# A change to a kernel

A Trainium2 kernel in Tile for eight cores. Each change is traced through the code before it is run; then its result is given, and at the end why.

## The inputs

From the reference program:

~~~python
D_MODEL = 1024
BATCH = 1
SEQ = 512
DEPTH = 2
GRID_W = 64
CTX_LEN = 256
N_EVEN = (DEPTH + 1) // 2
N_ODD = DEPTH // 2
EPS = 1e-6
CHUNK = 128
D_A = D_MODEL
A_GROUPS = 8
A_GROUP_DIM = D_A // A_GROUPS
D_B = D_MODEL
HYENA_ORDER = 2
SHORT_CONV = 3
FILTER_EMB = 33
FILTER_BANDS = (FILTER_EMB - 1) // 2
FILTER_HIDDEN = 64
DECAY_TARGET = 1e-2
FAST_DECAY_PCT = 0.3
SLOW_DECAY_PCT = 1.5
MIN_DECAY = math.log(DECAY_TARGET) / SLOW_DECAY_PCT
MAX_DECAY = math.log(DECAY_TARGET) / FAST_DECAY_PCT
D_IN_EVEN = 2 * D_A + (HYENA_ORDER + 1) * D_B
HEAD_DIM = 128
N_HEADS = D_MODEL // HEAD_DIM
N_KV_HEADS = 2
GQA_GROUP = N_HEADS // N_KV_HEADS
Q_BLOCK = 128
ROPE_THETA = 10000.0
D_QKV = (N_HEADS + 2 * N_KV_HEADS) * HEAD_DIM
D_FF = ((8 * D_MODEL + 3 * 256 - 1) // (3 * 256)) * 256
kernel_name = 'hybrid_gmlp_hyena_gqa_prefix_dit'
_first_inputs = setup_float32
_narrow_inputs = setup_float32
~~~

The reference program's inputs, by name, type and shape, before any split over the cores:

~~~text
x: bfloat16 [1, 512, 1024]
c: bfloat16 [1, 1024]
ctx: bfloat16 [1, 256, 1024]
c_ctx: bfloat16 [1024]
mod_w: bfloat16 [2, 1024, 6144]
mod_b: bfloat16 [2, 6144]
norm1_g: bfloat16 [2, 1024]
norm2_g: bfloat16 [2, 1024]
ffn_w_gu: bfloat16 [2, 1024, 5632]
ffn_w_down: bfloat16 [2, 2816, 1024]
even_w_in: bfloat16 [1, 1024, 5120]
gmlp_ln_g: bfloat16 [1, 1024]
gmlp_ln_b: bfloat16 [1, 1024]
gmlp_w_s: bfloat16 [1, 8, 128, 128]
gmlp_b_s: bfloat16 [1, 8, 128]
hyena_conv_w: bfloat16 [1, 3, 3072]
hyena_conv_b: bfloat16 [1, 3072]
hyena_f_w1: bfloat16 [1, 33, 64]
hyena_f_b1: bfloat16 [1, 64]
hyena_f_w2: bfloat16 [1, 64, 64]
hyena_f_b2: bfloat16 [1, 64]
hyena_f_w3: bfloat16 [1, 64, 4096]
hyena_freq: bfloat16 [1, 2, 64]
hyena_skip: bfloat16 [1, 2, 1024]
even_w_out: bfloat16 [1, 2048, 1024]
attn_w_qkv: bfloat16 [1, 1024, 1536]
attn_q_g: bfloat16 [1, 128]
attn_k_g: bfloat16 [1, 128]
attn_w_o: bfloat16 [1, 1024, 1024]
final_g: bfloat16 [1024]
~~~

## The kernel

This version passes the check below. Parts that the changes do not touch are left out, as marked.

~~~python
import contextlib
import math
import numpy as np
import concourse.bass as bass
from concourse import mybir
from concourse.replica_groups import get_cc_xor_peer_info
from concourse.libnrt import PhysicalAddress, get_dma_mask_from_physical, logical_to_physical_core_id
F32 = mybir.dt.float32
BF16 = mybir.dt.bfloat16
F16 = mybir.dt.float16
I32 = mybir.dt.int32
ACTF = mybir.ActivationFunctionType
OP = mybir.AluOpType
AX = mybir.AxisListType
ALL = ("core_a", "core_b", "hbm")
GROUPS = [list(range(8))]
NL, NCX = 512, 256
NT = NL + NCX
FF = 2816
FH = FF // 2
NM = FH // 128
MAGIC = 12582912.0
def input_shard_spec():
    return {
        "gmlp_ln_g": (None, ALL),
# ... lines 26 to 81 left out
def kernel(tc, ins, outs):
# ... lines 83 to 89 left out
    V, S, G, T, SP = nc.vector, nc.scalar, nc.gpsimd, nc.tensor, nc.sync
    with contextlib.ExitStack() as st:
        wp = st.enter_context(tc.sbuf_pool(name="wts", bufs=1))
        hys = st.enter_context(contextlib.ExitStack())
        hx = hys.enter_context(tc.sbuf_pool(name="hx", bufs=1))
        hy = hys.enter_context(tc.sbuf_pool(name="hy", bufs=1))
# ... lines 96 to 101 left out
        def tpp(shape, dt=BF16, name="tpp"):
            return ptile(shape, dt, "tp", 2, name)
# ... lines 104 to 108 left out
        def ld(event, out, in_):
            d = SP.dma_start(out=out, in_=in_)
            if event is not None:
                after(d, event)
        pid = SP.partition_id()
        misc = wp.tile([128, 384], F16, name="misc")
# ... lines 115 to 120 left out
        S.dma_start(out=misc[:], in_=misc_d[:, :])
        S.dma_start(out=Rc[8:16, :], in_=ins["c_ctx"].rearrange("(k p) -> k p", p=128))
# ... lines 123 to 126 left out
        S.dma_start(out=Rv1[12:28, :], in_=ins["norm1_g"].rearrange("l (k p) -> (l k) p", p=128))
        mwv = ins["mod_w"].rearrange("l (k p) n -> l p k n", p=128)
        modwa = hy.tile([128, 8, 256], BF16, tag="M12", name="modwa")
        gate, up, dn = [], [], []
        modwb = wp.tile([128, 8, 512], BF16, tag="gu0", name="modwb")
# ... lines 132 to 136 left out
        G.memset(w3p[:], 0.0)
        dec = hx.tile([128, 6, 128], F16, name="dec")
# ... lines 139 to 142 left out
        S.dma_start(out=zf[:].rearrange("p a b -> p (a b)"), in_=zf_d[:, :])
        S.dma_start(out=w1t[:], in_=ins["hyena_f_w1"][0])
        S.dma_start(out=Rf[0:1, 0:64], in_=ins["hyena_f_b1"][:, :])
        for h in range(2):
            G.dma_start(out=w2b[64 * h : 64 * h + 64, :], in_=ins["hyena_f_w2"][0])
        G.dma_start(out=Rf[1:2, 0:64], in_=ins["hyena_f_b2"][:, :])
        G.dma_start(out=Rf[2:4, 0:64], in_=ins["hyena_freq"][0])
# ... lines 150 to 152 left out
        def load_win(ev, *which):
            for i in which:
                ld(ev, win[:, :, i], wiv[:, :, slots[i], bass.ds(pid * 128, 128)])
# ... lines 156 to 158 left out
        def ldrow(event, key, n, src):
            w = 0 if key in ("cw", "cb", "sk") else 1
# ... lines 161 to 163 left out
            ld(event, (Rv2, Rv3)[w][a : a + n, :], src)
# ... lines 165 to 167 left out
        ldrow(None, "sk", 2, ins["hyena_skip"][0])
# ... lines 169 to 177 left out
        dft = hy.tile([128, 4 * 512 * 2 + 4 * 256 * 2 + 512 + 256], F16, tag="A12", name="dft")
# ... lines 179 to 184 left out
        wsn = hy.tile([128, 128], BF16, name="wsn")
        bsb = hy.tile([128, 128], BF16, name="bsb")
        guv = ins["ffn_w_gu"].rearrange("l (k p) (g f) -> l p k g f", p=128, g=2)
        hb_id = pid % 2
        def load_gu(l, g, t, event, h0=0, h1=4):
            for h in range(h0, h1):
                ld(event, t[:, 2 * h : 2 * h + 2], guv[l, :, 2 * h : 2 * h + 2, g, bass.ds(hb_id * FH, FH)])
        def load_dn(l, t, event, k0=0, k1=NM):
            v = ins["ffn_w_down"][l].rearrange("(k p) n -> p k n", p=128)
            ld(event, t[:, k0:k1], v[:, k0:k1])
        ident = misc[:, 0:128]
        swap = misc[:, 128:256]
        identb = wp.tile([128, 128], BF16, name="identb")
        V.tensor_copy(identb[:], ident)
# ... lines 199 to 207 left out
        def warm(func, dep):
            S.activation(dummy[:, 0:1], dep, func, scale=0.0)
        def nrsqrt(dst, src, scale, eps, shape, its=2):
            a = tp.tile(shape, F32, tag="nra", name="nra")
            t = tp.tile(shape, F32, tag="nrt", name="nrt")
            V.tensor_scalar(a[:], src, scale, eps, OP.mult, OP.add)
            V.tensor_scalar(dst.bitcast(I32), a[:].bitcast(I32), 1, None, OP.logical_shift_right)
            V.tensor_scalar(dst.bitcast(I32), dst.bitcast(I32), -1, 0x5F3759DF, OP.mult, OP.add)
            for _ in range(its):
                V.tensor_tensor(t[:], dst, dst, OP.mult)
                V.scalar_tensor_tensor(t[:], t[:], -0.5, a[:], OP.mult, OP.mult)
                V.scalar_tensor_tensor(dst, t[:], 1.5, dst, OP.add, OP.mult)
        def warm_pe(n):
            p = tpp([128, 384], F32, name="warm")
            for _ in range(n):
# ... lines 223 to 225 left out
        def vec(key, i=0, n=1):
            w, a = RV[key]
            return (vecs1, vecs2, vecs3)[w - 1][:, a + i : a + i + n]
        modT = {}
        NRM = {}
        def mod_mm(l, part, mT=None):
            n, key = ((2, "modba"), (4, "modbb"))[part]
            w = modw[l][part]
            mp = smp([128, n, 4], name=f"mp{l}{part}")
            for q in range(n):
                for k in range(8):
                    T.matmul(mp[:, q], lhsT=w[:, k, 128 * q : 128 * q + 128], rhs=cm[:, k], start=(k == 0), stop=(k == 7))
            ml = wp.tile([128, n, 2], F32, name=f"ml{l}{part}")
            b = vec(key, n * l, n).unsqueeze(2).to_broadcast([128, n, 2])
            mh = wp.tile([128, n, 2], F32, name=f"mh{l}{part}")
            V.tensor_tensor(mh[:], mp[:, :, 0:2], b, OP.add)
            modT["trig"] = V.tensor_tensor(ml[:], mp[:, :, 2:4], mh[:], OP.add)
            mT = mT if mT is not None else wp.tile([128, 8, 2 * n], F32, name=f"modT{l}{part}")
            modT[l, part] = mT[:].rearrange("p r (a c) -> p (r a) c", c=2)
            return mT, ml
        def mod_send(cc, sem, mT, ml):
            return cc.remote_dma_broadcast_einops(
                mT[:], ml[:].rearrange("p a b -> p (a b)"), remote_sem=sem, repeat="R p f -> S p R f"
            )
        def md(l, j, n=1):
            return modT[l, 0][:, j : j + n] if j < 16 else modT[l, 1][:, j - 16 : j - 16 + n]
        def mod_gain(l, which):
            key, jsh, jsc = (("n1", 0, 8), ("n2", 24, 32))[which]
            gg = wp.tile([128, 2, 8, 2], F32, name=f"gs{l}{which}")
            nb = vec(key, 8 * l, 8).unsqueeze(2).to_broadcast([128, 8, 2])
            got = V.scalar_tensor_tensor(gg[:, 0], md(l, jsc, 8), 1.0, nb, OP.add, OP.mult)
            V.tensor_copy(gg[:, 1], md(l, jsh, 8))
            ab = wp.tile([128, 2], F32, name=f"ab{l}{which}")
            V.tensor_reduce(ab[:], gg[:].rearrange("p a k c -> p c a k"), AX.XY, OP.add, apply_absolute_value=True)
# ... lines 260 to 265 left out
            gv = gg[:].rearrange("p a k c -> p (a k) c")
            V.tensor_tensor(gv, gv, ss[:].unsqueeze(1).to_broadcast([128, 16, 2]), OP.mult)
            NRM[l, which] = (gg[:, 0], gg[:, 1], sinv, ss)
            return got
        SEG = ((0, NL), (NL, NT))
        hX = hy.tile([128, 8 * NT], F16, tag="X12", name="hX")
        hTl = hX[:, 0:4096].rearrange("p (r k t) -> p r k t", r=8, k=8)
        hTc = hX[:, 4096:6144].rearrange("p (r k t) -> p r k t", r=8, k=8)
        hT = hy.tile([128, 8, NT], F16, name="hT")
        own = hy.tile([128, 8, 64], F16, name="own")
        ownc = hy.tile([128, 8, 32], F16, name="ownc")
        wout = wp.tile([128, 16, 1024], BF16, tag="wbig", name="wout")
        wov = ins["even_w_out"].rearrange("o (k p) n -> p (o k) n", p=128)
# ... lines 279 to 281 left out
        G.memset(w1p[:], 0.0)
        G.tensor_copy(w1p[:, 0, 0:64], w1t[:])
        G.tensor_copy(w1p[:, 1, 64:128], w1t[:])
        w2f = hx.tile([128, 128], F32, name="w2f")
        G.memset(w2f[:], 0.0)
        G.tensor_copy(Rf[:, 64:128], Rf[:, 0:64])
        with tc.manual_schedule(engines={mybir.EngineType.PE, mybir.EngineType.Activation, mybir.EngineType.DVE, mybir.EngineType.SP, mybir.EngineType.Pool}):
            cT = tpp([128, 16], name="cT")
            T.transpose(cT[:], Rc[:], identb[0:16, 0:16])
            csil = wp.tile([128, 16], F32, name="csil")
            S.activation(csil[:], cT[:], ACTF.Silu)
# ... lines 293 to 297 left out
            V.tensor_tensor(clo, csv, chi, OP.subtract)
            xj = hx.tile([96, 1024], BF16, tag="hd", name="xj")
            ssx = hx.tile([96, 1], F32, name="ssx")
            S.activation(xj[:], xo[:], ACTF.Square, accum_out=ssx[:])
            rsx = hx.tile([96, 1], F32, name="rsx")
            nrsqrt(rsx[:], ssx[:], 1.0 / 1024, 1e-6, [96, 1])
            xn = hx.tile([96, 1024], F16, tag="habs", name="xn")
            V.tensor_scalar(xn[:, 0:512], xo[:, 0:512], rsx[:], None, OP.mult)
            S.activation(xn[:, 512:1024], xo[:, 512:1024], ACTF.Copy, scale=rsx[:])
            vp = tpp([128, 28], name="vp")
            T.transpose(vp[:], Rv1[:], identb[0:28, 0:28])
            xnp = tpp([128, 8, 96], F16, name="xnp")
# ... lines 310 to 315 left out
            mTa, mla = mod_mm(0, 0)
            with tc.collective(replica_groups=GROUPS, shared_outs=[hTl, hTc, mTa[:]], sems=3) as cc:
                im = mod_send(cc, cc.sems[2], mTa, mla)
                il = cc.remote_dma_broadcast_einops(
                    hX[:, 0:4096].rearrange("p (r f) -> p r f", r=8), own[:].rearrange("p k t -> p (k t)"), remote_sem=cc.sems[0], repeat="R p f -> S p R f"
                )
                ic = cc.remote_dma_broadcast_einops(
                    hX[:, 4096:6144].rearrange("p (r f) -> p r f", r=8), ownc[:].rearrange("p k t -> p (k t)"), remote_sem=cc.sems[1], repeat="R p f -> S p R f"
                )
                G.tensor_copy(w2f[0:64, 0:64], w2b[0:64, :])
                G.tensor_copy(w2f[64:128, 64:128], w2b[64:128, :])
                cc.wait_inc(cc.sems[2], im, acquire=[mTa[:]])
                cc.wait_inc(cc.sems[0], il, acquire=[hTl])
                cc.wait_inc(cc.sems[1], ic, acquire=[hTc])
            fvp = tpp([128, 4], name="fvp")
            T.transpose(fvp[:], Rf[:], identb[0:4, 0:4])
# ... lines 332 to 334 left out
            def sin_layer(dst, mms, i):
                p = mmp([128, 384], name="sinp")
                for n, (lhsT, rhs) in enumerate(mms):
                    T.matmul(p[:], lhsT=lhsT, rhs=rhs, start=(n == 0), stop=(n == len(mms) - 1))
                arg = hx.tile([128, 384], F32, tag="sarg", name="sarg")
                V.tensor_scalar(arg[:], p[:], fv[:, i : i + 1], fv[:, 2 + i : 3 + i], OP.add, OP.mult)
                kk = hx.tile([128, 384], F32, tag="skk", name="skk")
                V.tensor_scalar(kk[:], arg[:], MAGIC, None, OP.add)
                V.scalar_tensor_tensor(kk[:], kk[:], MAGIC, arg[:], OP.subtract, OP.subtract)
                S.activation(dst[:], kk[:], ACTF.Sin, scale=-6.283185)
# ... lines 345 to 347 left out
            ev = mod_gain(0, 0)
            GS0, SH0, INV0, _ = NRM[0, 0]
            load_win(ev, 4, 1)
            ld(ev, dft[:, 0:2048], dft_d[:, 0:2048])
            ld(ev, dft[:, 2048:4096], dft_d[:, 2048:4096])
            ld(ev, dft[:, 4096:], dft_d[:, 4096:])
            load_win(ev, 2, 3)
            ldrow(ev, "lng", 1, ins["gmlp_ln_g"][:, :])
            ldrow(ev, "lnb", 1, ins["gmlp_ln_b"][:, :])
            ldrow(ev, "n2", 16, ins["norm2_g"].rearrange("l (k p) -> (l k) p", p=128))
            ldrow(ev, "fg", 8, ins["final_g"].rearrange("(k p) -> k p", p=128))
            ldrow(ev, "qg", 1, ins["attn_q_g"][:, :])
            ldrow(ev, "kg", 1, ins["attn_k_g"][:, :])
            assert row == [14, 28], row
# ... lines 362 to 369 stand in the diff
                )
                S.activation(
                    hT[:, k, NL:NT].rearrange("p (r t) -> p r t", r=8), hTc[:, :, k], ACTF.Identity, scale=GS0[:, k, 1:2], bias=SH0[:, k, 1:2]
                )
            warm_pe(4)
            hid2 = hx.tile([128, 384], F16, name="hid2")
            sin_layer(hid2, [(w2f[:], hid1[:])], 1)
            vp2 = tpp([128, 14], name="vp2")
            T.transpose(vp2[:], Rv2[:], identb[0:14, 0:14])
            V.tensor_copy(vecs2[:], vp2[:])
            cwe = wp.tile([128, 9, 2], F32, name="cwe")
            V.tensor_tensor(cwe[:], vec("cw", 0, 9).unsqueeze(2).to_broadcast([128, 9, 2]), INV0[:].unsqueeze(1).to_broadcast([128, 9, 2]), OP.mult)
            hbt = hy.tile([128, 3, NT], F32, tag="M12", name="hbt")
            vb, x1, x2 = hbt[:, 0], hbt[:, 1], hbt[:, 2]
            m4 = hy.tile([128, 4, NT], F32, tag="X12", name="m4")
            x2A, zB, sg, uT = m4[:, 0], m4[:, 1], m4[:, 2], m4[:, 3]
            v16 = hx.tile([128, 3, NT], BF16, tag="v16", name="v16")
            vb16, x116, r116 = v16[:, 0], v16[:, 1], v16[:, 2]
            tT = hx.tile([128, 3, 6, 128], BF16, name="tT")
            NJ = (4, 2)
            TOFF = (0, 4)
# ... lines 391 to 394 left out
            def itab(ti, g, j, lo, n):
                if ti == 1 and j == 0:
                    return Si[:, lo : lo + n] if g == 0 else Sic[:, lo : lo + n]
                return ctab(Ct if ti == 0 else St, g, j, lo, n)
            def totok(src, i, scales=None):
                d = tT[:, i]
                p = tpp([128, 6, 128], name="ttp")
                for t in range(6):
                    T.transpose(p[:, t], src[:, 128 * t : 128 * t + 128], identb[:])
                if scales is None:
                    S.copy(d[:], p[:])
                else:
                    S.mul(d[:, 0:4], p[:, 0:4], scales[0])
                    S.mul(d[:, 4:6], p[:, 4:6], scales[1])
                return d
            def ip_mm(s, g):
                a, b = SEG[g]
                p = mmp([128, 512], name="ip")
                for k in range(8):
                    T.matmul(p[:, 0 : b - a], lhsT=win[:, k, s], rhs=hT[:, k, a:b], start=(k == 0), stop=(k == 7))
                return p
            def ip_conv(s, g, p):
                a, b = SEG[g]
                n, ht = b - a, hbt[:, s]
                S.activation(ht[:, a:b], p[:, 0:n], ACTF.Identity, bias=vec("cb", s), scale=cwe[:, 3 + s, g : g + 1])
                V.scalar_tensor_tensor(ht[:, a + 1 : b], p[:, 0 : n - 1], cwe[:, s, g : g + 1], ht[:, a + 1 : b], OP.mult, OP.add)
                V.scalar_tensor_tensor(ht[:, a : b - 1], p[:, 1:n], cwe[:, 6 + s, g : g + 1], ht[:, a : b - 1], OP.mult, OP.add)
            hd = hx.tile([128, 6, 4, 128], BF16, tag="hd", name="hd")
            habs = hx.tile([128, 6, 4, 128], BF16, tag="habs", name="habs")
            def filt(t):
                p = mmp([128, 4, 128], name="hp")
                T.matmul(p[:], lhsT=hid2[:, 128 * (t % 3) : 128 * (t % 3) + 128], rhs=w3p[:, t // 3], start=True, stop=True)
                E = V
# ... lines 428 to 463 stand in the diff
            def spectra(g):
                nj, h = NJ[g], H[g]
                for ti, (tab, src) in enumerate(((Ct, hs), (Cf, hs), (St, hdf))):
                    part = (0, 2, 1)[ti]
                    for j in range(nj if ti != 1 else 1):
                        p = mmp([128, 2, 128], name="fp")
                        for t in range(nj):
                            T.matmul(p[:].rearrange("p a c -> p (a c)"), lhsT=ctab(tab, g, t, 128 * j, 128), rhs=src[:, TOFF[g] + t], start=(t == 0), stop=(t == nj - 1))
                        if j == 0 and ti != 2:
                            V.tensor_copy(h[:, :, part, j], p[:])
                            V.tensor_scalar(h[0:1, :, part, 0], h[0:1, :, part, 0], 0.5, None, OP.mult)
                        else:
                            (V.tensor_copy if j == 3 else S.copy)(h[:, :, part, j], p[:])
                    if ti == 1:
                        G.tensor_copy(h[:, :, 2, 1:], h[:, :, 0, 1:])
            def forward(zt, g):
                nj = NJ[g]
                zb = tp.tile([128, 2, 4, 128], BF16, tag="zb", bufs=2, name="zb")
                for ti, tab in enumerate((Ct, St)):
                    p = mmp([128, 4, 128], name="zp")
                    for j in range(nj):
                        for t in range(nj):
                            w = ctab(tab, g, t, 128 * j, 128)
                            if ti == 1 and j == 0:
                                w = ctab(Sf, g, t, 0, 128)
                            T.matmul(p[:, j], lhsT=w, rhs=zt[:, TOFF[g] + t], start=(t == 0), stop=(t == nj - 1))
                    S.copy(zb[:, ti, 0:nj], p[:, 0:nj])
                return zb
            def filtered(zb, g, o):
                nj, hh = NJ[g], H[g]
                f = nj * 128
                pc = tp.tile([128, 2, 4, 128], BF16, tag="pc", name="pc")
                pq = tp.tile([128, 2, 4, 128], BF16, tag="pq", name="pq")
                for i, d in enumerate((pc, pq)):
                    z = zb[:, i, 0:nj].rearrange("p j c -> p (j c)").unsqueeze(1).to_broadcast([128, 2, f])
# ... lines 499 to 505 stand in the diff
            def inverse(y, g):
                nj = NJ[g]
                p = mmp([128, 4, 128], name="yp")
                for t in range(nj):
                    for i in range(2 * nj):
                        ti, j = divmod(i, nj)
                        T.matmul(p[:, t], lhsT=itab(ti, g, j, 128 * t, 128), rhs=y[:, ti, j], start=(i == 0), stop=(i == 2 * nj - 1))
                sl = slice(TOFF[g], TOFF[g] + nj)
                V.tensor_tensor(g1T[:, sl], p[:, 0:nj], x1T[:, sl], OP.mult)
                V.tensor_tensor(z1T[:, sl], g1T[:, sl], r1T[:, sl], OP.add)
            def uproj(g):
# ... lines 517 to 530 stand in the diff
                        for t in ts:
                            for fb in range(2):
                                T.matmul(
                                    l1p[:, g, o : o + 1],
                                    lhsT=habs[:, t, 2 * fb + o],
                                    rhs=onesb[:, 0:1],
                                    start=(t == ts[0] and fb == 0),
                                    stop=(t == ts[-1] and fb == 1),
                                )
                invT = wp.tile([128, 2, 2], F32, name="invT")
                V.reciprocal(invT[:], l1p[:])
# ... lines 542 to 595 stand in the diff
                wsp = tpp([128, 128], name="wsp")
# ... lines 597 to 616 stand in the diff
                    p = mmp([128, 4, 128], name="svp")
                    for t in range(nj):
                        T.matmul(p[:, t], lhsT=vn[:, TOFF[g] + t], rhs=wsT[:], start=True, stop=True)
                    sv = tp.tile([128, 4, 128], F32, tag="sv", name="sv")
                    V.scalar_tensor_tensor(sv[:, 0:nj], p[:, 0:nj], vec("lng"), biasT[:].unsqueeze(1).to_broadcast([128, nj, 128]), OP.mult, OP.add)
                    o0, o1, w = OWN[g]
                    G.tensor_tensor(
                        ybuf[:, 0, :, o0:o1],
                        sv[:, 0:nj].rearrange("p a b -> p (a b)").rearrange("p (s t) -> p s t", s=8),
# ... lines 626 to 632 stand in the diff
                    p = mmp([128, 512], name="y2p")
                    for i in range(2 * nj):
                        ti, j = divmod(i, nj)
                        y = (y0, y1)[g]
                        T.matmul(p[:, 0 : b - a], lhsT=y[:, ti, j], rhs=itab(ti, g, j, 0, b - a), start=(i == 0), stop=(i == 2 * nj - 1))
                    yp.append(p)
                for g, (a, b) in enumerate(SEG):
                    n = b - a
                    tz = tp.tile([128, 512], F32, tag="tz", name="tz")
                    V.tensor_tensor(tz[:, 0:n], yp[g][:, 0:n], x2A[:, a:b], OP.mult)
                    o0, o1, w = OWN[g]
                    zev = V.tensor_tensor(
                        ybuf[:, 1, :, o0:o1],
                        tz[:, 0:n].rearrange("p (s t) -> p s t", s=8),
                        zB[:, a:b].rearrange("p (s t) -> p s t", s=8),
                        OP.add,
                    )
                cc.remote_dma_broadcast_einops(yall[:, 1], ybuf[:, 1], remote_sem=cc.sems[1], rearrange="R p S f -> S p R f")
                xop = tpp([128, 8, 96], name="xop")
                for k in range(8):
# ... lines 653 to 659 stand in the diff
        hys.close()
        at = st.enter_context(tc.sbuf_pool(name="att", bufs=1, reuse_waits="tile"))
        tp = st.enter_context(tc.sbuf_pool(name="tmp2", bufs=2, reuse_waits="tile"))
        up.append(at.tile([128, 8, FH], BF16, tag="gu1", name="up0"))
        dn.append(at.tile([128, NM, 1024], BF16, tag="dn", name="dn0"))
        load_gu(0, 1, up[0], zev)
        load_dn(0, dn[0], zev, 0, 6)
        modw1 = wp.tile([128, 8, 768], BF16, tag="W12", name="modw1")
        modw.append([modw1[:, :, 0:256], modw1[:, :, 256:768]])
        wqkv = wp.tile([128, 8, 1536], BF16, tag="wbig", name="wqkv")
        wqv = ins["attn_w_qkv"].rearrange("o (k p) n -> p (o k) n", p=128)
        rope = at.tile([128, 2, 96], F32, name="rope")
        wo = at.tile([128, 8, 1024], BF16, name="wo")
        SEGS = ((0, 64, 0), (64, 96, 1))
        class Norm:
# ... lines 675 to 679 left out
            def feed(self, m0, m1):
                w, n = self.w, m1 - m0
                sq = tp.tile([128, 4, 96], BF16, tag="sq", name="sq")
                S.activation(sq[:, 0:n, 0:w], xT[:, m0:m1, 0:w], ACTF.Square)
                for m in range(m0, m1):
                    T.matmul(self.ss[:, 0:w], lhsT=onesb[:], rhs=sq[:, m - m0, 0:w], start=(m == 0), stop=(m == 7))
                for a, b, c in self.segs:
                    G.tensor_tensor(
                        self.xg[:, m0:m1, a:b], xT[:, m0:m1, a:b], self.gs[:, m0:m1, c : c + 1].to_broadcast([128, n, b - a]), OP.mult
                    )
            def rstd(self):
                w = self.w
                rs = tp.tile([128, 96], F32, tag="nrs", name="nrs")
                S.activation(rs[:, 0:w], self.ss[:, 0:w], ACTF.Sqrt, bias=epsc[:], scale=1.0 / 1024)
                V.reciprocal(rs[:, 0:w], rs[:, 0:w])
                return rs
            def finish(self, dst, nextf):
                rs, w = self.rstd(), self.w
                warm(nextf, rs[0:1, 0:1])
                for eng, k0, k1 in ((V, 0, 4), (G, 4, 8)):
# ... lines 700 to 703 left out
                    for a, b, c in self.segs:
                        eng.tensor_tensor(
                            dst[:, k0:k1, a:b], self.xg[:, k0:k1, a:b], self.sh[:, k0:k1, c : c + 1].to_broadcast([128, n, b - a]), OP.add
                        )
        def gated_add(p, m, l, j, segs):
            for a, b, c in segs:
                e = V.scalar_tensor_tensor(xT[:, m, a:b], p[:, a:b], md(l, j + m)[:, 0, c : c + 1], xT[:, m, a:b], OP.mult, OP.add)
            return e
        norm = Norm(0, 1, SEGS)
        for m in range(8):
            p = mmp([128, 96], name="op")
            for i in range(16):
                a, r = divmod(i, 8)
                T.matmul(p[:], lhsT=wout[:, a * 8 + r, 128 * m : 128 * m + 128], rhs=yall[:, a, r], start=(i == 0), stop=(i == 15))
            ev = gated_add(p, m, 0, 16, SEGS)
            norm.feed(m, m + 1)
            if m == 0:
                warm(ACTF.Sqrt, xT[0:1, 0, 0:1])
# ... lines 722 to 724 left out
        def pair_send(cc, arm, dst, src, sem):
            peer = get_cc_xor_peer_info(arm.logical, 1, node_id_4=arm.node_id_4)
            cc.remote_dma(
                dst, src, remote_sem=sem, pid=peer.peer_pid, routing_id=peer.peer_routing_id, dma_engine_mask=peer.peer_dma_mask
            )
            return bin(peer.peer_dma_mask).count("1")
        def ffn(l, segs, norm, after_add, hook):
            w = segs[-1][1]
            inv = NRM[l, 1][2]
            h2 = at.tile([128, 2, 8, w], F16, tag="h2", name=f"h2_{l}")
            norm.finish(h2[:, 0], ACTF.Silu)
            with tc.collective(replica_groups=GROUPS, shared_outs=[h2[:, 1]], sems=1, alternate_barrier_sems=True) as cc:
                for arm in tc.SwitchCoreId([mybir.EngineType.Pool], n=128):
                    n = pair_send(cc, arm, h2[:, 1], h2[:, 0], cc.sems[0])
                cc.wait_inc(cc.sems[0], n, acquire=[h2[:, 1]])
            act = at.tile([128, NM, 2, w], BF16, tag="act", name=f"act{l}")
            for mt in range(NM):
                p = mmp([128, 2, 2, w], name="gup")
                halves = ((0, 1), (1, 2)) if mt < 3 else ((0, 2),)
                for gi, wt in enumerate((gate[l], up[l])):
# ... lines 745 to 754 left out
                for a, b, c in segs:
                    S.activation(sg_[:, :, a:b], p[:, 0, :, a:b], ACTF.Silu, scale=inv[:, c : c + 1])
                    e = V.scalar_tensor_tensor(act[:, mt, :, a:b], p[:, 1, :, a:b], inv[:, c : c + 1], sg_[:, :, a:b], OP.mult, OP.mult)
                hook(mt, e)
            warm(ACTF.Sqrt, act[0:1, NM - 1, 0, 0:1])
            pb = at.tile([128, 8, w], BF16, tag="pb", name=f"pb{l}")
            rb = at.tile([128, 8, w], BF16, tag="rb", name=f"rb{l}")
            with tc.collective(replica_groups=GROUPS, shared_outs=[rb[:]], sems=2, alternate_barrier_sems=True) as cc:
                for m in range(8):
# ... lines 764 to 766 left out
                    for a, b, c in segs:
                        S.activation(pb[:, m, a:b], p[:, 1, a:b], ACTF.Copy, scale=md(l, 40 + m)[:, 0, c : c + 1])
                    gated_add(p[:, 0], m, l, 40, segs)
                for arm in tc.SwitchCoreId([mybir.EngineType.Pool], n=128):
                    for h in range(2):
                        n = pair_send(cc, arm, rb[:, 4 * h : 4 * h + 4], pb[:, 4 * h : 4 * h + 4], cc.sems[h])
                for h in range(2):
                    cc.wait_inc(cc.sems[h], n, acquire=[rb[:, 4 * h : 4 * h + 4]])
            for h in range(2):
                e = V.tensor_tensor(xT[:, 4 * h : 4 * h + 4, 0:w], xT[:, 4 * h : 4 * h + 4, 0:w], rb[:, 4 * h : 4 * h + 4], OP.add)
# ... lines 777 to 779 left out
        def hook0(mt, e):
            if mt == 0:
                load_dn(0, dn[0], e, 6, NM)
                ld(e, modw1[:, :, 0:256], mwv[1, :, :, bass.ds(pid * 256, 256)])
                ld(e, modw1[:, :, 256:768], mwv[1, :, :, bass.ds(pid * 512 + 2048, 512)])
                ld(e, rope[:].rearrange("p a b -> p (a b)"), rope_d.rearrange("r p f -> (r p) f")[bass.ds(pid * 128, 128), :])
                ld(e, wqkv[:, 0:4], wqv[:, 0:4])
                ld(e, wqkv[:, 4:8], wqv[:, 4:8])
            if mt == 5:
                m0, m1 = mod_mm(1, 0), mod_mm(1, 1)
                with tc.collective(replica_groups=GROUPS, shared_outs=[m0[0][:], m1[0][:]], sems=2) as cc:
                    i0 = mod_send(cc, cc.sems[0], *m0)
                    i1 = mod_send(cc, cc.sems[1], *m1)
                    cc.wait_inc(cc.sems[0], i0, acquire=[m0[0][:]])
                    cc.wait_inc(cc.sems[1], i1, acquire=[m1[0][:]])
            if mt == 9:
                ev = mod_gain(1, 0)
                mod_gain(1, 1)
                wov_ = ins["attn_w_o"].rearrange("o (k p) n -> p (o k) n", p=128)
                ld(ev, wo[:, 0:4], wov_[:, 0:4])
                ld(ev, wo[:, 4:8], wov_[:, 4:8])
            if mt == NM - 1:
                gate.append(wp.tile([128, 8, FH], BF16, tag="gu0", name="gate1"))
                load_gu(1, 0, gate[1], e, 0, 2)
# ... lines 804 to 808 left out
        ev = ffn(0, SEGS, norm, feed1, hook0)
        load_gu(1, 0, gate[1], ev, 2, 4)
        INV2, SS2 = NRM[1, 0][2], NRM[1, 0][3]
        h1 = at.tile([128, 8, 96], F16, name="h1")
        norm1.finish(h1, ACTF.Sqrt)
# ... lines 814 to 827 left out
        qkv_g = vec("qg", 0, 2)
# ... lines 829 to 848 left out
        def qk_norm_rope(p, n, w, gi, dst, nm):
# ... lines 850 to 852 left out
            S.activation(sq[:, 0:f], pf, ACTF.Square)
# ... lines 854 to 857 left out
            if nm == "k":
                for a, b, c in SEGS:
                    S.activation(rv_[:, :, a:b], sv_[:, :, a:b], ACTF.Sqrt, bias=esk[:, c : c + 1], scale=1.0 / 128)
                V.reciprocal(rq[:, 0:f], rq[:, 0:f])
            else:
                S.activation(rq[:, 0:f], ss[:, 0:f], ACTF.Ln, bias=es[:, 0:1], scale=2.0**-47)
                S.activation(rq[:, 0:f], rq[:, 0:f], ACTF.Exp, bias=exb[:], scale=-0.5)
            qn = tp.tile([128, 512], F16, tag="qn", name="qn")
# ... lines 866 to 871 left out
            G.tensor_tensor(vb_, qn_, rope[:, 0:1, 0:w].to_broadcast([128, n, w]), OP.mult)
            V.tensor_tensor(va, sw_, rope[:, 1:2, 0:w].to_broadcast([128, n, w]), OP.mult)
            V.tensor_tensor(dst[:], va, vb_, OP.add)
        kf = at.tile([128, 2, 96], F16, name="kf")
        qf = at.tile([128, 8, 64], F16, name="qf")
        kall = at.tile([128, 8, 192], F16, name="kall")
        vall = at.tile([96, 8, 256], BF16, name="vall")
        with tc.collective(replica_groups=GROUPS, shared_outs=[kall[:], vall[:]], sems=2) as cc:
            i1 = cc.remote_dma_broadcast_einops(vall[:], vsb[:], remote_sem=cc.sems[1], repeat="R p f -> S p R f")
            qk_norm_rope(kp, 2, 96, 1, kf, "k")
            i0 = cc.remote_dma_broadcast_einops(kall[:], kf[:].rearrange("p a t -> p (a t)"), remote_sem=cc.sems[0], repeat="R p f -> S p R f")
            qk_norm_rope(qp, 8, 64, 0, qf, "q")
            cc.wait_inc(cc.sems[0], i0, acquire=[kall[:]])
            cc.wait_inc(cc.sems[1], i1, acquire=[vall[:]])
        oT = at.tile([128, 4, 128], BF16, name="oT")
        kav = kall[:].rearrange("p r (h t) -> p h r t", h=2)
        def scores(i):
# ... lines 889 to 891 left out
            for q in range(2):
                p = mmp([128, 4, 96], name="scp")
                T.matmul(p[:], lhsT=qf[:, 2 * i : 2 * i + 2].rearrange("p a t -> p (a t)"), rhs=kav[:, h, 4 * q : 4 * q + 4], start=True, stop=True)
                e = V.tensor_reduce(mx[:, q : q + 1], p[:], AX.XY, OP.max)
# ... lines 896 to 898 left out
            pr = tp.tile([128, 8, 96], F16, tag="pr", name="pr")
            sm_ = tp.tile([128, 2], F32, tag="sms", name="sms")
            for q in range(2):
                S.activation(pr[:, 4 * q : 4 * q + 4], sp2[q][:], ACTF.Exp, bias=nm[:], scale=lsc[:], accum_out=sm_[:, q : q + 1])
            rc = tp.tile([128, 1], F32, tag="rc", name="rc")
            V.tensor_tensor(rc[:], sm_[:, 0:1], sm_[:, 1:2], OP.add)
            V.reciprocal(rc[:], rc[:])
            dg = tp.tile([128, 128], F16, tag="dg", name="dg")
# ... lines 907 to 976 left out
        with tc.collective(replica_groups=GROUPS, shared_outs=[oall[:]], sems=2, alternate_barrier_sems=True) as cc:
            for arm in tc.SwitchCoreId([mybir.EngineType.Pool], n=512):
                r = arm.logical % 8
                if r:
                    phys, mask = root_of(arm)
                    for h in range(2):
                        cc.remote_dma(
                            oall[:, r, h], osb[:, h], remote_sem=cc.sems[h], pid=phys.pnc, routing_id=phys.rid, dma_engine_mask=mask
                        )
                else:
# ... lines 987 to 991 left out
                    for h in range(2):
                        cc.wait_inc(cc.sems[h], n, acquire=[oall[:, :, h]])
# ... lines 994 to 997 left out
~~~

## The check

Each version is built for the chip and then run in the instruction-level simulator with its race detector on. The run must end, and the outputs must be finite and agree with the reference within bounds. A version can fail by a data race, a semaphore race, a deadlock, NaN or inf, wrong values, a read of memory that it has not written, or a refusal by the build. The simulator fills memory that was never written with NaN and refuses most reads of bytes that still belong to an earlier tile. Tile gives a tile its slot at its first write; tiles of one tag take their slots in the order in which the code first writes them, while other ready work may be reordered; a deadlock over slots is found when the kernel is built.

## Change 1, to the kernel above

~~~diff
--- before.py
+++ after.py
@@ -362,8 +362,6 @@
             ld(ev, wsn[:], ins["gmlp_w_s"][0, 0])
             ld(ev, bsb[:], ins["gmlp_b_s"][0].to_broadcast([128, 128]))
             ld(ev, modwb[:], mwv[0, :, :, bass.ds(pid * 512 + 2048, 512)])
-            for i in range(2):
-                ld(ev, wout[:, 4 * i : 4 * i + 4], wov[:, 4 * i : 4 * i + 4])
             for k in range(8):
                 V.tensor_scalar(
                     hT[:, k, 0:NL].rearrange("p (r t) -> p r t", r=8), hTl[:, :, k], GS0[:, k, 0:1], SH0[:, k, 0:1], OP.mult, OP.add
@@ -428,36 +426,28 @@
                 E.tensor_tensor(hd[:, t], p[:], dec[:, t].unsqueeze(1).to_broadcast([128, 4, 128]), OP.mult)
                 if t in (0, 4):
                     E.memset(hd[0:1, t, 2:4], 0.0)
-                S.activation(habs[:, t], hd[:, t], ACTF.Abs)
+            def fabs(t):
+                G.tensor_scalar(habs[:, t], hd[:, t], -1.0, None, OP.mult)
+                G.tensor_tensor(habs[:, t], habs[:, t], hd[:, t], OP.max)
             junk2 = hx.tile([128, 128], BF16, name="junk2")
             gv = hy.tile([128, 6, 128], F32, name="gv")
             st_ = wp.tile([128, 2, 6], F32, name="st_")
-            def vproj(g):
+            def v_mm(g):
                 p = mmp([128, 4, 128], name="vpp")
                 for t in range(TOFF[g], TOFF[g] + NJ[g]):
                     for k in range(8):
                         T.matmul(p[:, t - TOFF[g]], lhsT=hT[:, k, 128 * t : 128 * t + 128], rhs=win[:, k, 4], start=(k == 0), stop=(k == 7))
+                return p
+            def v_act(g, p):
                 for t in range(TOFF[g], TOFF[g] + NJ[g]):
                     S.activation(gv[:, t], p[:, t - TOFF[g]], ACTF.Gelu, scale=INV0[:, g : g + 1], accum_out=st_[:, 0, t : t + 1])
-            def vsq(t):
-                V.scalar_tensor_tensor(junk2[:], gv[:, t], 1.0, gv[:, t], OP.mult, OP.mult, accum_out=st_[:, 1, t : t + 1])
+            def v_sq(g):
+                for t in range(TOFF[g], TOFF[g] + NJ[g]):
+                    S.activation(junk2[:], gv[:, t], ACTF.Square, accum_out=st_[:, 1, t : t + 1])
             def hsum(sl):
                 hf_, hb_ = (hd[:, sl, 2 * i : 2 * i + 2].rearrange("p t a c -> p t (a c)") for i in range(2))
                 V.tensor_tensor(hs[:, sl], hf_, hb_, OP.add)
                 G.tensor_tensor(hdf[:, sl], hf_, hb_, OP.subtract)
-            p0, p1 = ip_mm(0, 0), ip_mm(0, 1)
-            ip_conv(0, 0, p0)
-            filt(0)
-            ip_conv(0, 1, p1)
-            filt(1)
-            G.tensor_copy(vb16, vb)
-            filt(2)
-            vproj(0)
-            filt(3)
-            hsum(slice(0, 4))
-            filt(4)
-            filt(5)
-            vproj(1)
             sta = wp.tile([128, 8, 12], F32, name="sta")
             gate.append(None)
             H = [hy.tile([128, 2, 3, NJ[g], 128], BF16, name=f"H{g}") for g in range(2)]
@@ -499,7 +489,7 @@
                     V.tensor_tensor(d[:, :, 0:nj].rearrange("p a j c -> p a (j c)"), z, hh[:, o, i : i + 2].rearrange("p a j c -> p a (j c)"), OP.mult)
                 y = tp.tile([128, 2, 4, 128], BF16, tag="yy", bufs=2, name="yy")
                 V.tensor_tensor(y[:, 0, 0:nj], pc[:, 0, 0:nj], pq[:, 0, 0:nj], OP.subtract)
-                G.tensor_tensor(y[:, 1, 0:nj], pc[:, 1, 0:nj], pq[:, 1, 0:nj], OP.add)
+                V.tensor_tensor(y[:, 1, 0:nj], pc[:, 1, 0:nj], pq[:, 1, 0:nj], OP.add)
                 return y
             z1T = hy.tile([128, 6, 128], BF16, name="z1T")
             g1T = hy.tile([128, 6, 128], BF16, name="g1T")
@@ -517,14 +507,47 @@
                 a, b = SEG[g]
                 p = ip_mm(3, g)
                 S.activation(uT[:, a:b], p[:, 0 : b - a], ACTF.Gelu, scale=INV0[:, g : g + 1])
-            with tc.collective(replica_groups=GROUPS, shared_outs=[sta[:]], sems=1) as cc:
+            ybuf = wp.tile([128, 2, 8, 96], BF16, name="ybuf")
+            OWN = ((0, 64, 64), (64, 96, 32))
+            yall = wp.tile([128, 2, 8, 96], BF16, name="yall")
+            mTb = wp.tile([128, 8, 8], F32, name="modTb")
+            r1 = zB
+            with tc.collective(replica_groups=GROUPS, shared_outs=[sta[:], mTb[:]], sems=2) as cc:
+                p0, p1 = ip_mm(0, 0), ip_mm(0, 1)
+                ip_conv(0, 0, p0)
+                filt(0)
+                pa = v_mm(0)
+                pb = v_mm(1)
+                v_act(0, pa)
+                ip_conv(0, 1, p1)
+                filt(1)
+                filt(2)
+                v_act(1, pb)
+                v_sq(0)
+                filt(3)
+                v_sq(1)
+                G.tensor_copy(vb16, vb)
+                hsum(slice(0, 4))
+                inc = cc.remote_dma_broadcast_einops(sta[:], st_[:].rearrange("p a b -> p (a b)"), remote_sem=cc.sems[0], repeat="R p f -> S p R f")
+                x10, x11 = ip_mm(1, 0), ip_mm(1, 1)
+                filt(4)
+                filt(5)
                 vbT = totok(vb16, 0)
-                for g in range(2):
-                    ip_conv(1, g, ip_mm(1, g))
+                ip_conv(1, 0, x10)
+                ip_conv(1, 1, x11)
+                hsum(slice(4, 6))
+                _, mlb = mod_mm(0, 1, mTb)
+                imb = mod_send(cc, cc.sems[1], mTb, mlb)
+                for i in range(4):
+                    ld(modT["trig"], wout[:, 4 * i : 4 * i + 4], wov[:, 4 * i : 4 * i + 4])
+                gate[0] = wp.tile([128, 8, FH], BF16, tag="gu0", name="gate0")
+                load_gu(0, 0, gate[0], modT["trig"])
                 for t in range(6):
-                    vsq(t)
-                inc = cc.remote_dma_broadcast_einops(sta[:], st_[:].rearrange("p a b -> p (a b)"), remote_sem=cc.sems[0], repeat="R p f -> S p R f")
-                hsum(slice(4, 6))
+                    fabs(t)
+                V.scalar_tensor_tensor(r1, vb, vec("sk", 0), x1, OP.mult, OP.mult)
+                uproj(0)
+                uproj(1)
+                spectra(0)
                 l1p = smp([128, 2, 2], name="l1p")
                 for g, ts in enumerate((range(4), range(4, 6))):
                     for o in range(2):
@@ -542,54 +565,9 @@
                 invn = wp.tile([128, 2], F32, name="invn")
                 for g in range(2):
                     V.tensor_scalar(invn[:, g : g + 1], invT[:, g, 1:2], 1.0 / (512, 256)[g], None, OP.mult)
+                G.tensor_copy(r116, r1)
                 for g, (a, b) in enumerate(SEG):
                     G.tensor_scalar(x116[:, a:b], x1[:, a:b], invT[:, g, 0:1], None, OP.mult)
-                V.scalar_tensor_tensor(r116, vb, vec("sk", 0), x1, OP.mult, OP.mult)
-                spectra(0)
-                zb0 = forward(vbT, 0)
-                y0 = filtered(zb0, 0, 0)
-                cc.wait_inc(cc.sems[0], inc, acquire=[sta[:]])
-            ybuf = wp.tile([128, 2, 8, 96], BF16, name="ybuf")
-            OWN = ((0, 64, 64), (64, 96, 32))
-            yall = wp.tile([128, 2, 8, 96], BF16, name="yall")
-            mTb = wp.tile([128, 8, 8], F32, name="modTb")
-            with tc.collective(replica_groups=GROUPS, shared_outs=[yall[:], mTb[:]], sems=3) as cc:
-                spectra(1)
-                x1T = totok(x116, 1, (1.0 / 512, 1.0 / 256))
-                r1T = totok(r116, 2)
-                zb1 = forward(vbT, 1)
-                y1 = filtered(zb1, 1, 0)
-                p20 = ip_mm(2, 0)
-                ip_conv(2, 0, p20)
-                sts = wp.tile([128, 2, 6], F32, name="sts")
-                V.tensor_reduce(sts[:].rearrange("p a b -> p (a b)"), sta[:].rearrange("p r f -> p f r"), AX.X, OP.add)
-                inverse(y0, 0)
-                p21 = ip_mm(2, 1)
-                inverse(y1, 1)
-                _, mlb = mod_mm(0, 1, mTb)
-                imb = mod_send(cc, cc.sems[2], mTb, mlb)
-                gate[0] = wp.tile([128, 8, FH], BF16, tag="gu0", name="gate0")
-                for i in range(2, 4):
-                    ld(modT["trig"], wout[:, 4 * i : 4 * i + 4], wov[:, 4 * i : 4 * i + 4])
-                load_gu(0, 0, gate[0], modT["trig"])
-                ip_conv(2, 1, p21)
-                mu = wp.tile([128, 6], F32, name="mu")
-                G.tensor_scalar(mu[:], sts[:, 0], 1.0 / 1024, None, OP.mult)
-                mu2 = wp.tile([128, 6], F32, name="mu2")
-                G.tensor_tensor(mu2[:], mu[:], mu[:], OP.mult)
-                var = wp.tile([128, 6], F32, name="var")
-                G.tensor_scalar(var[:], sts[:, 1], 1.0 / 1024, None, OP.mult)
-                G.tensor_tensor(var[:], var[:], mu2[:], OP.subtract)
-                G.tensor_scalar(var[:], var[:], 0.0, None, OP.max)
-                lrs = wp.tile([128, 6], F32, name="lrs")
-                nrsqrt(lrs[:], var[:], 1.0, 1e-5, [128, 6])
-                vn = hy.tile([128, 6, 128], F16, name="vn")
-                for t in range(6):
-                    G.tensor_scalar(vn[:, t], gv[:, t], mu[:, t : t + 1], lrs[:, t : t + 1], OP.subtract, OP.mult)
-                uproj(0)
-                zb0 = forward(z1T, 0)
-                y0 = filtered(zb0, 0, 1)
-                uproj(1)
                 vp3 = tpp([128, 28], name="vp3")
                 T.transpose(vp3[:], Rv3[:], identb[0:28, 0:28])
                 V.tensor_copy(vecs3[:], vp3[:])
@@ -597,20 +575,36 @@
                 T.transpose(wsp[:], wsn[:], identb[:])
                 wsT = hy.tile([128, 128], BF16, name="wsT")
                 S.copy(wsT[:], wsp[:])
-                zb1 = forward(z1T, 1)
-                gp = tpp([128, 6, 128], name="gp")
-                for t in range(6):
-                    T.transpose(gp[:, t], g1T[:, t], identb[:])
-                S.activation(sg, gp[:].rearrange("p a b -> p (a b)"), ACTF.Copy, scale=vec("sk", 1))
-                for g, (a, b) in enumerate(SEG):
-                    S.activation(x2A[:, a:b], x2[:, a:b], ACTF.Copy, scale=invn[:, g : g + 1])
                 rsp = mmp([128, 512], name="rsp")
                 T.matmul(rsp[:, 0:128], lhsT=onesb[:], rhs=wsT[:], start=True, stop=True)
                 biasT = hy.tile([128, 128], F32, name="biasT")
                 V.scalar_tensor_tensor(biasT[:], rsp[:, 0:128], vec("lnb"), bsb[:], OP.mult, OP.add)
-                y1 = filtered(zb1, 1, 1)
-                V.scalar_tensor_tensor(zB, r116, vec("sk", 1), sg, OP.mult, OP.add)
-                G.tensor_tensor(zB, zB, x2, OP.mult)
+                cc.wait_inc(cc.sems[0], inc, acquire=[sta[:]])
+                cc.wait_inc(cc.sems[1], imb, acquire=[mTb[:]])
+            with tc.collective(replica_groups=GROUPS, shared_outs=[yall[:]], sems=2) as cc:
+                sts = wp.tile([128, 2, 6], F32, name="sts")
+                V.tensor_reduce(sts[:].rearrange("p a b -> p (a b)"), sta[:].rearrange("p r f -> p f r"), AX.X, OP.add)
+                mu = wp.tile([128, 6], F32, name="mu")
+                V.tensor_scalar(mu[:], sts[:, 0], 1.0 / 1024, None, OP.mult)
+                mu2 = wp.tile([128, 6], F32, name="mu2")
+                V.tensor_tensor(mu2[:], mu[:], mu[:], OP.mult)
+                var = wp.tile([128, 6], F32, name="var")
+                V.scalar_tensor_tensor(var[:], sts[:, 1], 1.0 / 1024, mu2[:], OP.mult, OP.subtract)
+                V.tensor_scalar(var[:], var[:], 0.0, None, OP.max)
+                lrs = wp.tile([128, 6], F32, name="lrs")
+                nrsqrt(lrs[:], var[:], 1.0, 1e-5, [128, 6])
+                vn = hy.tile([128, 6, 128], F16, name="vn")
+                for t in range(6):
+                    V.tensor_scalar(vn[:, t], gv[:, t], mu[:, t : t + 1], lrs[:, t : t + 1], OP.subtract, OP.mult)
+                zb0 = forward(vbT, 0)
+                spectra(1)
+                y0 = filtered(zb0, 0, 0)
+                x1T = totok(x116, 1, (1.0 / 512, 1.0 / 256))
+                zb1 = forward(vbT, 1)
+                r1T = totok(r116, 2)
+                y1 = filtered(zb1, 1, 0)
+                p20 = ip_mm(2, 0)
+                ip_conv(2, 0, p20)
                 for g, (a, b) in enumerate(SEG):
                     n = b - a
                     nj = NJ[g]
@@ -626,7 +620,24 @@
                         uT[:, a:b].rearrange("p (s t) -> p s t", s=8),
                         OP.mult,
                     )
+                    if g == 0:
+                        inverse(y0, 0)
+                        p21 = ip_mm(2, 1)
                 inc = cc.remote_dma_broadcast_einops(yall[:, 0], ybuf[:, 0], remote_sem=cc.sems[0], rearrange="R p S f -> S p R f")
+                inverse(y1, 1)
+                ip_conv(2, 1, p21)
+                zb0 = forward(z1T, 0)
+                gp = tpp([128, 6, 128], name="gp")
+                for t in range(6):
+                    T.transpose(gp[:, t], g1T[:, t], identb[:])
+                S.activation(sg, gp[:].rearrange("p a b -> p (a b)"), ACTF.Copy, scale=vec("sk", 1))
+                y0 = filtered(zb0, 0, 1)
+                zb1 = forward(z1T, 1)
+                V.scalar_tensor_tensor(zB, r1, vec("sk", 1), sg, OP.mult, OP.add)
+                G.tensor_tensor(zB, zB, x2, OP.mult)
+                for g, (a, b) in enumerate(SEG):
+                    S.activation(x2A[:, a:b], x2[:, a:b], ACTF.Copy, scale=invn[:, g : g + 1])
+                y1 = filtered(zb1, 1, 1)
                 yp = []
                 for g, (a, b) in enumerate(SEG):
                     nj = NJ[g]
@@ -653,7 +664,6 @@
                     T.transpose(xop[:, k], xo[:, 128 * k : 128 * k + 128], identb[0:96, 0:96])
                 xT = wp.tile([128, 8, 96], F32, name="xT")
                 S.copy(xT[:], xop[:])
-                cc.wait_inc(cc.sems[2], imb, acquire=[mTb[:]])
                 cc.wait_inc(cc.sems[0], inc, acquire=[yall[:, 0]])
                 cc.wait_inc(cc.sems[1], inc, acquire=[yall[:, 1]])
         mod_gain(0, 1)
~~~

### Trace

1. The hunks, in order.
- Hunk 1: the early loads of `wout[:, 0:8]` (SP) are removed.
- Hunk 2: `habs` moves from an ACT Abs to two Pool ops in `fabs`. `vproj` is split into `v_mm` and `v_act`, and `vsq` becomes `v_sq`. The squares move from DVE to ACT, writing `junk2` and `st_[:, 1]`. The in-line block from `p0, p1` to `vproj(1)` is removed.
- Hunk 3: the `y[:, 1]` add in `filtered` moves from Pool to DVE.
- Hunk 4: `ybuf`, `yall` and `mTb` are made earlier, and `r1 = zB` (m4[:, 1], tag X12). The first collective now has `sta` and `mTb` with two semaphores. The in-line projections and filters, `mod_mm(0, 1)`, the four `wout` loads, the `gate0` load and `uproj` move into it; `spectra(0)` moves earlier inside it.
- Hunk 5: `r116` becomes a Pool copy of `r1`. The middle of the old second collective goes.
- Hunk 6: the waits on both semaphores end collective one. Collective two has `yall` and two semaphores. Statistics move to DVE, and `forward` and `filtered` are reordered.
- Hunk 7: `inverse(y0, 0)` and `p21` go inside the `g == 0` trip; the second-order convolution follows the first send.
- Hunk 8: the `sems[2]` wait is removed.

2. `wout`. The old loads covered i = 0, 1 early and i = 2, 3 later. The new `for i in range(4)` covers rows 0:4, 4:8, 8:12 and 12:16, so all 16. The event is `modT["trig"]`, set inside `mod_mm(0, 1, mTb)`, which stands just above. The first read is the `op` loop, much later. Closed.

3. `gate0` and `modwb` share tag `gu0`. `modwb` is loaded under `ev`, read by `mod_mm(0, 1)`, and `gate[0]` is first written by `load_gu` after that. On SP the `modwb` load precedes all of these, so SP never waits for a load standing behind it. `vec("modbb", ...)` must be filled: the old `mod_mm(0, 1)` also ran before `vecs3` was copied, and `vecs2` is copied before the collective in both versions. Its row does not lie in a vector that fills later. Closed.

4. `fabs`. `G.tensor_scalar(habs, hd, -1.0, mult)` then `G.tensor_tensor(habs, habs, hd, max)` gives max(-x, x) = |x|, exact in BF16. Both operands are SBUF, which Pool may reach. The second op reads what the first wrote on the same partitions. The Trainium skill (GPSIMD Engine Reference) warns of Pool to Pool reads across different cores; here each core reads only its own 16 partitions, and Tile also tracks the dependency. For t = 0, 3 and 5, `filt(t)` has written `hd[:, t]`, including the memset rows at 0 and 4, before `fabs` begins. `l1p` reads `habs` after all six. `xn`, the earlier holder of tag `habs`, is read only by the transposes into `xnp`, long before. Closed.

5. Statistics sent. `v_act(0, pa)` writes `gv` 0..3 and `st_[:, 0, 0:4]`; `v_act(1, pb)` writes 4, 5; `v_sq(0)` and `v_sq(1)` write `st_[:, 1, 0:6]`. The send of `st_` stands after `v_sq(1)`, so all 12 columns are written. `accum_out` with Square is the form used for `ssx`. In `v_mm`, four groups of k = 0..7 follow one another in a bank; a `start` at t = 1 clears bits while group 0 is already complete, so its data stays. Closed.

6. PSUM slots under in-order queues: can a held tile block PE? The `mm` tiles come in order p0, p1, hp0, pa, pb, hp1. p0 is freed by `ip_conv(0, 0)`, hp0 by `filt(0)`; p1 by `ip_conv(0, 1)`, which on ACT follows `v_act(0, pa)`, and `pa` does not need p1's slot if hp0's or p0's serves. Even three slots progress: p0, p1, hp0; then pa in p0's or hp0's slot, pb in the other.
Next, `x10`, `x11` are held over hp4, hp5 and `totok`. They are freed by `ip_conv(1, ...)`, on ACT behind the `totok` copy, which needs PE past hp5. Two slots would lock; three suffice, since hp4 is freed by DVE. The `mm` count is in the omitted lines. With 8 banks and 2 given to `tp`, a count of two is not shown by anything printed. This stays a small residual doubt.

7. Later `mm` holds. `p21` is taken after `inverse(y0, 0)`'s tile is used, and held over svp for g = 1 and `inverse(y1, 1)`'s tile, until `ip_conv(2, 1)`. svp is freed by DVE before that. Two slots suffice here. The `tp` tiles (vp3, wsp, ttp, gp) are each evacuated at once, and `mp01` is read before `l1p` is written. Closed.

8. `r1 = zB`. Is `m4` free when `r1` is written? Tag X12 was held by `hX`, read by the `hT` loop on DVE and ACT before; the first m4 write is now the DVE `r1` op, with `uproj` after it. No wait leads back. `vb` is complete after `ip_conv(0, 0)` and `(0, 1)`, `x1` after `ip_conv(1, 0)` and `(1, 1)`, all above. Does anything overwrite `zB` before its last use? `uproj` writes `uT` = m4[:, 3], `sg` is m4[:, 2], `x2A` is m4[:, 0]. The Pool copy to `r116` reads `r1` and is a tracked read before the later in-place DVE write. That write gives r1*sk1 + sg elementwise, as before with more precision. Then `zB * x2` needs `ip_conv(2, 0)` and `(2, 1)`: both precede it. Closed.

9. Semaphores. Collective one: sems[0] receives `sta` sends and is waited with `inc` taken from that send; sems[1] receives `mTb` sends and is waited with `imb`. Neither is reused inside. Collective two has sems[0] and [1] for `yall[:, 0]` and `[:, 1]`, with `inc` reassigned by its first send; the `sems[2]` wait went with its send, so no index is out of range. Could a fast core's next ready signal mix with the first barrier? A core leaves collective one only when every peer's `sta` arrived, and a peer sends only after its own barrier. Both sends depend on local work alone (ACT and DVE), before any wait, so cores do not wait in a ring. Closed.

10. Statistics. `var` = sts1 * (1/1024) - mu2 through mult then subtract: the sign is right. `vn` uses `mu` and `lrs` on DVE, as SBUF pointer scalars. `biasT` needs `vecs3`, copied just above; `wsT` is made before `rsp`. Closed.

11. Hyena order. `filtered(zb0, 0, 0)` uses H[0] from `spectra(0)`; `spectra(1)` uses `hs[4:6]` from the second `hsum` and precedes `filtered(zb1, 1, 0)`. `x1T` and `r1T` precede both `inverse` calls. `forward(z1T, 0)` follows `inverse(y0, 0)`, `forward(z1T, 1)` follows `inverse(y1, 1)`, and `gp` reads all six of `g1T` after both.
Tag `yy` with 2 buffers: the new y0 takes the slot read by `inverse(y0, 0)`, the new y1 that of `inverse(y1, 1)`; both reads stand earlier on PE. Tag `zb` with 2 also turns over after `filtered`. `invn` is made in collective one before `x2A`. Closed.

12. Weighing. No new tile enlarges SBUF: `r1` is a view. No certain fault was found. The riskiest new access is `r1` living in `zB`, closed by `uT`, `sg` and `x2A` being other quarters of m4 and by the in-place op standing after the `r116` copy. The only open place is the unseen `mm` slot count with `x10`, `x11` held. The forecast is a pass.

Verdict before the run: it passes the check (chance of passing: 87 in 100).

### Result

The version was refused by the build.

~~~text
AssertionError: tensor_tensor on nc.gpsimd: max with in0 dt.bfloat16, in1 dt.bfloat16 and out dt.bfloat16 has no Pool-engine datapath: with a floating-point out the Pool engine runs only pow, or add, subtract and mult on floating-point inputs (neuron-cc: NCC_IBIR766 "the Pool engine only supports pow/add/subtract/mult for float TensorTensor", or NCC_IXCG966 / NCC_IXCG083 when in0 is a 32- or 64-bit integer); use nc.vector.tensor_tensor
~~~

## Trying a fix

The message refuses a tensor_tensor on nc.gpsimd: op max, with in0, in1 and out all dt.bfloat16. The Pool engine runs only pow, add, subtract and mult there. The line is `G.tensor_tensor(habs[:, t], habs[:, t], hd[:, t], OP.max)` in `fabs`, which change 1 put in place of the ACT Abs; `habs` and `hd` are both BF16. Step 4 checked the arithmetic and SBUF reach but not whether Pool has the operation. A repair can supply the maximum on an engine that has it, without returning the work to ACT. The Vector engine, which the message names, does so; the negation is a `tensor_scalar` mult and can stay on Pool. No other printed `G.tensor_tensor` uses max: they use add, subtract or mult.

~~~diff
--- before.py
+++ after.py
@@ -429,5 +429,5 @@
             def fabs(t):
                 G.tensor_scalar(habs[:, t], hd[:, t], -1.0, None, OP.mult)
-                G.tensor_tensor(habs[:, t], habs[:, t], hd[:, t], OP.max)
+                V.tensor_tensor(habs[:, t], habs[:, t], hd[:, t], OP.max)
             junk2 = hx.tile([128, 128], BF16, name="junk2")
             gv = hy.tile([128, 6, 128], F32, name="gv")
~~~

The maximum of -x and x now runs on the Vector engine and still gives |x| exactly. Each DVE op waits for Pool's negation of the same slice; that negation needs only `hd`, which DVE wrote earlier, so no wait leads back. No tile or slot is added. The refusal came at build time and may hide a later fault: the `mm` slots under `x10` and `x11`, or barrier semaphores between the two collectives. Neither looks likely. Chance of passing: 82 in 100.

The patched version passed the check.

The run confirms that moving the maximum to VectorE cures the refusal, and that nothing it hid fails the check; the patched version was not run on a chip. The try's words that the negation needs only `hd` leave out the slot: the first write of `habs` also waits for the last use of `xn`, the earlier tile of that tag, and that use stands earlier in the code. The negation stays on Pool. Given up is the second half of the move to Pool: each slice now passes from Pool to VectorE, whose queue waits for Pool. One `V.scalar_tensor_tensor` with mult then max could replace both lines; no run tried that.

## Why change 1 failed

The deciding rule is known from the message: it goes by instruction form, operation and dtype, and it is applied when the instruction is built, whatever the schedule. Before the change the absolute value was an `S.activation` with `ACTF.Abs` on ScalarE, so no Pool `tensor_tensor` was asked for it and the rule did not apply.

On a chip. The build refuses this version, so no program exists and nothing reaches a chip.

The trace in hindsight. Step 4 went wrong. It noted "Both operands are SBUF, which Pool may reach", checked the order across cores and closed. Being able to reach the memory was taken as proof that the engine can run the operation on that dtype. The printed code held a warning: the other printed Pool `tensor_tensor` calls use mult, add or subtract, and the removed `G.tensor_scalar(var[:], var[:], 0.0, None, OP.max)` was another instruction form. The exact list of allowed operations is known only from the message.

Step 9 also rests on a false premise: "A core leaves collective one only when every peer's `sta` arrived". Here a `cc.wait_inc` declares the count and itself holds no engine; this core's later reads and writes of the buffers in `acquire=` wait for it. So a core may run on past the end of collective one, and the step did not show that the ready signals stay apart. Nor do both sends rest on "local work alone": `st_` is computed from `hT`, which is filled from `hTl` and `hTc`, the peers' data of an earlier collective. The patched version keeps both collectives and passed, so neither slip decided the result. Step 6's doubt about the `mm` slots did not come true either: the patched version was built with that order unchanged. Step 12's "No certain fault was found" falls with step 4.

To carry over. When a change moves an elementwise op to Pool, check the ALU op together with the dtypes for that instruction form, not only the memory: a floating-point `tensor_tensor` there takes only pow, add, subtract and mult.
